# A change to a kernel

A Trainium2 kernel in raw Bass for eight cores. Each change is traced through the code before it is run; then its result is given, and at the end why.

## The inputs

From the reference program:

~~~python
D_MODEL = 1024
BATCH = 32
SEQ = 2048
DEPTH = 1
N_HEADS = 16
N_KV_HEADS = 4
HEAD_DIM = 64
D_ATTN = N_HEADS * HEAD_DIM
D_KV = N_KV_HEADS * HEAD_DIM
WINDOW = 128
BLOCK = 128
KSPAN = BLOCK + 2 * WINDOW
NEG_INF = -1e30
D_CONV = D_MODEL
CONV_WIDTH = 3
N_EXPERTS = 16
CAPACITY_FACTOR = 2
D_FF_EXPERT = 2048
DEEPNORM_ALPHA = (2.0 * DEPTH) ** 0.25
DEEPNORM_BETA = (8.0 * DEPTH) ** -0.25
LN_EPS = 1e-5
IN_SPLITS = (D_ATTN, D_KV, D_KV, D_CONV, D_CONV, D_CONV, D_MODEL, D_MODEL)
D_IN = sum(IN_SPLITS)
SPLIT_IDX = [int(c) for c in np.cumsum(IN_SPLITS)[:-1]]
def setup_inputs(seed: int = 0) -> dict:
    key = jax.random.key(seed)
    ks = jax.random.split(key, 18)
    f32 = jnp.float32
    nrm = lambda k, s: jax.random.normal(k, s, f32)
    L = DEPTH
    col_scale = np.ones((D_IN,), np.float32)
    col_scale[D_ATTN + D_KV:D_ATTN + 2 * D_KV] = DEEPNORM_BETA
    w_in = nrm(ks[3], (L, D_MODEL, D_IN)) * (D_MODEL ** -0.5) * jnp.asarray(col_scale)
    return {
        "x": nrm(ks[0], (BATCH, SEQ, D_MODEL)),
        "ln0_g": 1.0 + 0.02 * nrm(ks[1], (D_MODEL,)),
        "ln0_b": 0.02 * nrm(ks[2], (D_MODEL,)),
        "w_in": w_in,
        "conv_w": nrm(ks[4], (L, CONV_WIDTH, D_CONV)) * (CONV_WIDTH ** -0.5),
        "attn_sink": 0.5 * nrm(ks[5], (L, N_HEADS)),
        "w_attn_o": nrm(ks[6], (L, D_ATTN, D_MODEL)) * (D_ATTN ** -0.5) * DEEPNORM_BETA,
        "w_conv_o": nrm(ks[7], (L, D_CONV, D_MODEL)) * (D_CONV ** -0.5) * DEEPNORM_BETA,
        "w_out": nrm(ks[8], (L, D_MODEL, D_MODEL)) * (D_MODEL ** -0.5) * DEEPNORM_BETA,
        "ln1_g": 1.0 + 0.02 * nrm(ks[9], (L, D_MODEL)),
        "ln1_b": 0.02 * nrm(ks[10], (L, D_MODEL)),
        "w_router": nrm(ks[11], (L, D_MODEL, N_EXPERTS)) * (D_MODEL ** -0.5),
        "w_gate": nrm(ks[12], (L, N_EXPERTS, D_MODEL, D_FF_EXPERT)) * (D_MODEL ** -0.5),
        "w_up": nrm(ks[13], (L, N_EXPERTS, D_MODEL, D_FF_EXPERT)) * (D_MODEL ** -0.5),
        "w_down": nrm(ks[14], (L, N_EXPERTS, D_FF_EXPERT, D_MODEL)) * (D_FF_EXPERT ** -0.5) * DEEPNORM_BETA,
        "ln2_g": 1.0 + 0.02 * nrm(ks[15], (L, D_MODEL)),
        "ln2_b": 0.02 * nrm(ks[16], (L, D_MODEL)),
    }
~~~

## The kernel

This version passes the check below. Parts that the changes do not touch are left out, as marked.

~~~python
import numpy as np
import concourse.bass as bass
import concourse.mybir as mybir
from contextlib import ExitStack
from concourse.bass_utils import run_bass_kernel_spmd
F32 = mybir.dt.float32
BF16 = mybir.dt.bfloat16
I32 = mybir.dt.int32
U32 = mybir.dt.uint32
AF = mybir.ActivationFunctionType
ALU = mybir.AluOpType
D = 1024
SEQ = 2048
NT16 = SEQ // 128
NEXP = 16
CAP = 256
DFF = 2048
ALPHA = 2.0 ** 0.25
EPS = 1e-5
NCORES = 8
WBIG_COLS = 9728
OQ, OKV, OCONV, OE1, OE2, OWO = 0, 1024, 1536, 4608, 6656, 8704
NFS = 7
PPS = 27
def key_blocks(n):
    return [kb for kb in (n - 1, n, n + 1) if 0 <= kb < NT16]
class Program:
    def __init__(self, nseq):
        self.nseq = nseq
        self.steps = []
        self.seen = {}
        self.ordinal = {}
        self.held = {}
        self.bank_of = {}
        self.former = {}
        self.turn = {}
    def take(self, use, bank):
        self.bank_of[use] = bank
        self.former[use] = self.held.get(bank)
        self.held[bank] = use
    def next_bank(self, ring):
        i = self.turn.get(ring, 0)
        self.turn[ring] = i + 1
        return ring[i % len(ring)]
    def put(self, *st):
        k = st[0]
        self.seen[k] = self.seen.get(k, 0) + 1
        self.ordinal[st] = self.seen[k]
        self.steps.append(st)
        if k in ("q", "k", "v"):
            self.take(st + (0,), self.next_bank((0, 1, 2, 3)))
        elif k == "cv":
            self.take(st + (0,), st[4] if st[4] < 2 else 2 + (st[2] * 4 + st[3]) % 2)
        elif k == "p3":
            self.take(st + (0,), st[5])
        elif k == "qk":
            for kbi in range(len(key_blocks(st[2]))):
                self.take(st + (kbi,), self.next_bank((4, 5, 6)))
        elif k in ("pv", "otr", "xtr", "rt"):
            self.take(st + (0,), 7)
        elif k == "wo":
            self.take(st + (0,), 4)
            self.take(st + (1,), 5)
        elif k == "x1t":
            self.take(st + (0,), 6)
    def at(self, *st):
        return self.ordinal[st]
def spread(P, main, side):
    done = 0
    for i, st in enumerate(main):
        P.put(*st)
        upto = (i + 1) * len(side) // len(main)
        while done < upto:
            for x in side[done]:
                P.put(*x)
            done += 1
def order_of_work(nseq):
    P = Program(nseq)
    NJ = 2 * nseq
    def norm_out(s, t):
        return [[("wo", s, t)], [("sm", s, t - 1)] if t % 8 else [], [("ln1b", s, t)], [("x1b", s, t), ("x1t", s, t, 0)],
                [("x1t", s, t, 1)] + ([("zl", s, t + 2)] if t % 8 < 6 else []), [("rt", s, t)], [("ex", s, t)]]
    def norm_in(s, t):
        more = [("xl", s, t + 3)] if t + 3 < NT16 else []
        return [[("ln0", s, t)], [("ln0b", s, t), ("x16", s, t)] + more, [("xtr", s, t)], [("xev", s, t)]]
    def frames(s_out, t_out, s_in, t_in, n):
        side = []
        if s_out is not None:
            side.append([("zl", s_out, t_out), ("zl", s_out, t_out + 1)])
        for j in range(n):
            go = norm_out(s_out, t_out + j) if s_out is not None else None
            gi = norm_in(s_in, t_in + j) if s_in is not None else None
            if go and gi:
                side += [go[0], gi[0], go[1], go[2], gi[1], go[3], gi[2], go[4], gi[3], go[5], go[6]]
            else:
                side += go or gi
        if s_out is not None:
            side.append([("sm", s_out, t_out + n - 1)])
        return side
    def heads(s, n0, n1):
        side = []
        b0, b1 = 4 * n0, 4 * n1
        for b in range(b0, b1 + 3):
            if b < b1:
                side.append([("qk", s, b // 4, b % 4)])
            if b - 2 >= b0 and (b - 2) % 4 == 3:
                side.append([("otr", s, (b - 2) // 4)])
                side.append([("oev", s, (b - 2) // 4)])
            if b0 <= b - 1 < b1:
                side.append([("pv", s, (b - 1) // 4, (b - 1) % 4)])
                side.append([("on", s, (b - 1) // 4, (b - 1) % 4)])
        return side
    def load(p):
        if p < nseq * PPS:
            P.put("wl", p)
    def project(s, h):
        m = []
        for c in range(8):
            m += [("q", s, c, tg) for tg in (2 * h, 2 * h + 1)]
            if h == 1 and c % 4 == 3:
                m.append(("wl", s * PPS + 3 + c // 4))
        for j in range(2):
            m += [("k", s, j, tg) for tg in (2 * h, 2 * h + 1)]
        m += [("v", s, t) for t in range(8 * h, 8 * h + 8)]
        if h == 1:
            m.append(("wl", s * PPS + 5))
        return m
    def convolve(s):
        m = []
        order = [(c, tg) for c in range(8) for tg in range(4)]
        for i, (c, tg) in enumerate(order):
            m.append(("cv", s, c, tg, 0))
            if i > 0:
                m.append(("cy", s) + order[i - 1])
            m.append(("cv", s, c, tg, 1))
            if i > 0:
                m.append(("cvo", s) + order[i - 1])
            m.append(("cv", s, c, tg, 2))
            if tg == 3:
                m.append(("wl", s * PPS + 6 + c))
        return m + [("cy", s) + order[-1], ("cvo", s) + order[-1]]
    def merge(s, h):
        m = []
        for c in range(8):
            for tg in (2 * h, 2 * h + 1):
                m += [("p3", s, h, c, tg, i) for i in range(4)]
            p = s * PPS + 14 + 8 * h + c
            if p < nseq * PPS:
                m.append(("wl", p))
        return m
    for p in range(3):
        load(p)
    for t in range(3):
        P.put("xl", 0, t)
    for g in frames(None, 0, 0, 0, 8):
        for st in g:
            P.put(*st)
    for s in range(nseq):
        spread(P, project(s, 0), frames(s - 1 if s > 0 else None, 8, s, 8, 8))
        P.put("vones", s)
        spread(P, project(s, 1), heads(s, 0, 4))
        spread(P, convolve(s), heads(s, 4, 16))
        for st in merge(s, 0):
            P.put(*st)
        nxt = s + 1 if s + 1 < nseq else None
        if nxt is not None:
            for t in range(3):
                P.put("xl", nxt, t)
        spread(P, merge(s, 1), frames(s, 0, nxt, 0, 8))
    for g in frames(nseq - 1, 8, None, 0, 8):
        for st in g:
            P.put(*st)
    state = {"issued": 0}
    def want(i):
        while state["issued"] < min(NEXP * 8 - 4, i + 3):
            P.put("ml", state["issued"])
            state["issued"] += 1
    P.put("topk")
    for j in range(NJ):
        P.put("gath", 0, j)
    want(1)
    P.put("wdl", 0)
    for j in range(NJ):
        P.put("xgt", 0, j)
    for e in range(NEXP - 1):
        for j in range(NJ):
            P.put("gath", e + 1, j)
        for fg in range(4):
            want(e * 8 + fg * 2)
            want(e * 8 + fg * 2 + 1)
            if e == NEXP - 2:
                P.put("wx", fg)
            for fc in range(4):
                for so in range(0, 256 * nseq, 512):
                    P.put("gu", e, fg * 4 + fc, so)
        want(e * 8 + 8)
        want(e * 8 + 9)
        for j in range(NJ):
            for jj in range(0 if j == 0 else j + 1, min(j + 2, NJ)):
                P.put("xgt", e + 1, jj)
            P.put("dn", e, j)
        P.put("wdl", e + 1)
    last = NEXP - 1
    ready = []
    def one_fin():
        i = ready.pop(0)
        if i % NT16 == 0:
            for m in range(NFS - 3):
                P.put("fl", i + m)
        if i % NT16 + NFS - 3 < NT16:
            P.put("fl", i + NFS - 3)
        if i >= 2:
            P.put("fo", i - 2)
        P.put("fs", i)
        if i >= 1:
            P.put("fc", i - 1)
    for s in range(nseq):
        for f in range(16):
            P.put("gu", last, f, 256 * s)
            if f == 1 and s > 0:
                P.put("dn", last, 2 * s - 2)
                P.put("dn", last, 2 * s - 1)
            if ready and (f >= 8 or ready[0] % NT16 >= 8):
                one_fin()
        if s + 1 < nseq:
            ready += range(s * NT16, (s + 1) * NT16)
    P.put("dn", last, NJ - 2)
    P.put("dn", last, NJ - 1)
    ready += range((nseq - 1) * NT16, nseq * NT16)
    while ready:
        one_fin()
    P.put("fc", nseq * NT16 - 1)
    P.put("fo", nseq * NT16 - 2)
    P.put("fo", nseq * NT16 - 1)
    return P
def build(nseq):
    NT = nseq * SEQ
    NJ = 2 * nseq
    NR = nseq * 16
    NG = NT // 8 // 128
    SOS = list(range(0, 256 * nseq, 512))
    nc = bass.Bass("TRN2", target_bir_lowering=False)
    P = order_of_work(nseq)
    at = P.at
    def din(name, shape, dt=F32):
        return nc.dram_tensor(name, shape, dt, kind="ExternalInput").ap()
    x_d = din("x", [NT, D])
    wbig_d = din("wbig", [D, WBIG_COLS])
    wr_d = din("wr", [128, 8 * 16])
    cw_d = din("cw", [128, 24])
    gb_d = din("gb", [128, 6 * D])
    sink_d = din("sinkb", [128, 16])
    emat_d = din("emat", [128, 3 * 16 * 128])
    ident_d = din("ident", [128, 128])
    ones_d = din("ones16", [16, 16])
    offs_d = din("offs", [64, 1])
    wg_d = din("w_gate", [NEXP, D, DFF])
    wu_d = din("w_up", [NEXP, D, DFF])
    wd_d = din("w_down", [NEXP, DFF, D])
    out_d = nc.dram_tensor("out", [NT, D], F32, kind="ExternalOutput").ap()
    xn_d = nc.dram_tensor("xn_s", [NT, D], F32, kind="Internal").ap()
    x1b_d = nc.dram_tensor("x1b_s", [NT, D], BF16, kind="Internal").ap()
    acc_d = nc.dram_tensor("acc_s", [NT, D], F32, kind="Internal").ap()
    aff_d = nc.dram_tensor("aff_s", [64, SEQ], F32, kind="Internal").ap()
    ctx = ExitStack()
    ctx = ExitStack()
    with ctx:
        def sb(name, shape, dt):
            return ctx.enter_context(nc.sbuf_tensor("s_" + name, shape, dt))
        def sem(name):
            return ctx.enter_context(nc.semaphore(name))
        ctx.enter_context(nc.allow_low_precision("bf16 matmul operands, fp32 accumulate"))
        xnT_t = sb("xnT", [128, 16384], BF16)
        bufQ_t = sb("bufQ", [128, 16384], BF16)
        bufY_t = sb("bufY", [128, 16384], BF16)
        kv_t = sb("kv", [128, 8256], BF16)
        wsl_t = sb("wsl", [128, 3, 4096], BF16)
        wo_t = sb("wo", [128, 8192], BF16)
        W_t = sb("W", [128, 6152], F32)
        sm_t = sb("sm", [16, 384], F32)
        gb01 = sb("gb01", [128, 4, D], F32)
        emat_t = sb("emat", [128, 6144], BF16)
        identb = sb("identb", [128, 128], BF16)
        identf = sb("identf", [128, 128], F32)
        wr_t = sb("wr", [128, 8, 16], F32)
        cw_t = sb("cw", [128, 8, 3], F32)
        esink = sb("esink", [128, 16], F32)
        ones16 = sb("ones16", [16, 16], F32)
        offs_t = sb("offs", [64, 1], F32)
        st_t = sb("stats", [128, 8, 12], F32)
        mv_t = sb("mv", [128, 8, 2], F32)
        rs_t = sb("rstd", [128, 8, 2], F32)
        den_t = sb("den", [128, 2, 8], F32)
        cst_t = sb("consts", [128, 4], F32)
        ps_t = ctx.enter_context(nc.psum_tensor("p_ps", [128, 8, 512], F32))
        xnT = xnT_t[:, :].rearrange("p (c t) -> p c t", c=8)
# ... lines 297 to 314 left out
        def Wf(off, n):
            return W_t[:, off:off + n]
        def Wb(off, n):
            return W_t[:, off:off + n].bitcast(BF16)
        def psb(b):
            return ps_t[:, b, :]
        def ps8b(b):
            return ps_t[:, b, :].bitcast(BF16).rearrange("p (c t) -> p c t", c=8)
        def xin(i):
            return Wf((i % 3) * 1024, 1024)
        def xn16(i):
            return Wb(3072 if i % 2 == 0 else 5632, 512)
        def out_area(i, off, n):
            t = bufQ_t if i % 16 < 8 else bufY_t
            o = (0 if i % 16 < 8 else 8192) + off
            return t[:, o:o + n]
        def zb(i):
            return out_area(i, (i % 2) * 2048, 2048).bitcast(F32)
        def x1T(i):
            return out_area(i, 4096, 2048).bitcast(F32).rearrange("p (c t) -> p c t", c=8)
        def x1b(i):
            return out_area(i, 6144 + (i % 2) * 1024, 1024)
        def merged(h):
            return (kv_t if h == 0 else bufY_t)[:, 0:8192].rearrange("p (c t) -> p c t", c=8)
        def expo(m):
            return Wf((m % 2) * 512, 512)
        def prob(m):
            return Wb(1024 + (m % 6) * 256, 256)
        def yatt(n):
            return Wb(2560 + (n % 2) * 512, 512)
        U0, YT = 3584, 5634
        def gate(i, a):
            return Wf(3584 + (2 * (i % 2) + a) * 512, 512)
        def fin(i):
            q = i % NFS
            if q == 0:
                return Wf(3072, 1024)
            if q < 3:
                return gb01[:, 1 + q, :]
            return bufQ_t[:, 8192 + (q - 3) * 2048:8192 + (q - 2) * 2048].bitcast(F32)
        def last_slot(i):
            if i < 2:
                v = xnT_t[:, i * 4096:(i + 1) * 4096]
            elif i == 2:
                v = emat_t[:, 0:4096]
            else:
                v = wo_t[:, 4096:8192]
            return v.rearrange("p (k f) -> p k f", k=8)
        def hlast(s):
            return bufQ_t[:, (s % 2) * 4096:(s % 2 + 1) * 4096].rearrange("p (c t) -> p c t", c=16)
        def ye(i):
            return Wf(1024 + (i % 2) * 1024, 1024)
# ... lines 367 to 369 left out
        S = {}
# ... lines 371 to 393 left out
        def nth(st):
            if st[0] == "p3":
                return st[1] * 32 + st[2] * 16 + st[3] * 2 + st[4] % 2 + 1
            return st[1] * 32 + st[2] * 4 + st[3] + 1
# ... lines 398 to 415 left out
        def bank(e, use):
            if P.former[use] is not None:
                e.wait_ge(*emptied(P.former[use]))
            return P.bank_of[use]
        def piece_user(p):
            s, i = divmod(p, PPS)
            if i < 2:
                return S["pe_q"], at("q", s, i * 4 + 3, 3)
            if i == 2:
                return S["pe_v"], at("v", s, 15)
            if i < 11:
                return S["pe_cv"], at("cv", s, i - 3, 3, 2)
            h, c = divmod(i - 11, 8)
            return S["pe_p3"], at("p3", s, h, c, 2 * h + 1, 3)
        def slot(p, n):
            return wsl_t[:, p % 3, 0:8 * n].rearrange("p (k f) -> p k f", k=8)
        def piece_in(p):
            return wls[p % 3], 16 * sum(2 if q % PPS >= 11 else 1 for q in range(p % 3, p + 1, 3))
        def mslot(m):
            t = wsl_t[:, m % 4, :] if m % 4 < 3 else wo_t[:, 0:4096]
            return t.rearrange("p (k f) -> p k f", k=8)
        def mpiece_in(m):
            return mls[m % 4], 16 * (m // 4 + 1)
        def group(e, out, pairs):
            n = len(pairs)
            ins = None
            for i, (l, r) in enumerate(pairs):
                ins = e.matmul(out, l, r, start=(i == 0), stop=(i == n - 1))
            return ins
        def pe(e):
            e.wait_ge(S["cst"], 16 * 7)
            e.wait_ge(S["cstw"], 16 * 2)
            for st in P.steps:
# ... lines 449 to 614 left out
                elif k == "dn":
# ... lines 616 to 621 left out
                    if j == 0:
                        e.wait_ge(S["v_gu"], (x + 1) * 16 * len(SOS) if not last else at("gu", x, 15, 0))
                        e.wait_ge(S["wds"], 64 * (x + 1))
                        if last:
# ... lines 626 to 774 left out
        def dve(e):
            n_self = [0]
            def chain(ins):
                ins.then_inc(S["v_self"], 1)
                n_self[0] += 1
            def chained():
                e.wait_ge(S["v_self"], n_self[0])
# ... lines 782 to 785 left out
            e.tensor_tensor(out=esink[:, :], in0=esink[:, :], in1=esink[:, :], op=ALU.add)
            chain(e.tensor_scalar(out=cw_t[:, :, :], in0=cw_t[:, :, :], scalar1=0.5, scalar2=None, op0=ALU.mult))
            chained()
            e.memset(den_t[:, :, :], 0.0).then_inc(S["v_const"], 1)
            for st in P.steps:
# ... lines 791 to 928 left out
                elif k == "topk":
# ... lines 930 to 943 left out
                    chained()
                    e.tensor_scalar(out=idxf, in0=idxf, scalar1=offs_t[0:NR, 0:1], scalar2=None, op0=ALU.add).then_inc(S["v_idf"], 1)
                    e.wait_ge(S["pe_tk"], 1)
                    e.tensor_copy(idxT[:, :, 0:NR], ps_t[:, 1, 0:128].rearrange("p (a c) -> p a c", a=2)[:, :, 0:NR]).then_inc(S["v_idx"], 1)
# ... lines 948 to 967 left out
                elif k == "fs":
# ... lines 969 to 973 left out
                    e.wait_ge(S["a_f"], i + 1)
                    chain(e.tensor_scalar(out=mv_t[:, q, 0:1], in0=st_t[:, q, 0:1], scalar1=1.0 / D, scalar2=None, op0=ALU.mult))
                    chained()
                    chain(e.scalar_tensor_tensor(out=st_t[:, q, 2:3], in0=mv_t[:, q, 0:1], scalar=mv_t[:, q, 0:1], in1=cst_t[:, 0:1], op0=ALU.mult,
# ... lines 978 to 990 left out
        def pool(e):
# ... lines 992 to 998 left out
            for st in P.steps:
# ... lines 1000 to 1052 left out
                elif k == "gath":
# ... lines 1054 to 1061 left out
                    if x >= 2 and j == 0:
                        e.wait_ge(S["pe_xgt"], at("xgt", x - 2, NJ - 1))
                    e.indirect_dma_start(out=xg[:, x % 2, j, :], out_offset=None, in_=x1b_d[:, :],
                                         in_offset=bass.IndirectOffsetOnAxis(ap=idxT[:, half, col:col + 1], axis=0)).then_inc(gas[x % 2], 16)
                elif k == "wdl":
# ... lines 1067 to 1092 left out
                elif k == "dn":
# ... lines 1094 to 1103 left out
                    e.indirect_dma_start(out=acc_d[:, :], out_offset=bass.IndirectOffsetOnAxis(ap=idxT[:, half, col:col + 1], axis=0),
                                         in_=ye(j), in_offset=None, compute_op=ALU.add).then_inc(scs[j % 2], 16)
        def sp(e):
            for dst, src in ((gb01[:, :, :], gb_d[:, 0:4 * D].rearrange("p (a d) -> p a d", a=4)), (identf[:, :], ident_d),
# ... lines 1108 to 1180 left out
def _alibi_table():
    slopes = (2.0 ** (-8.0 * np.arange(1, 17) / 16)).astype(np.float64)
    j = np.arange(128)[:, None]
    i = np.arange(128)[None, :]
    E = np.zeros((128, 3, 16, 128), np.float32)
    for typ, dist in enumerate((128 + i - j, np.abs(i - j), 128 + j - i)):
        valid = dist <= 128
        for h in range(16):
            E[:, typ, h, :] = np.where(valid, np.exp(-slopes[h] * dist), 0.0)
    return E.reshape(128, -1)
def _prep_shared(inp):
# ... lines 1192 to 1218 left out
    gbs = [inp["ln0_g"], inp["ln0_b"], inp["ln1_g"][0], inp["ln1_b"][0], inp["ln2_g"][0], inp["ln2_b"][0]]
    gb = np.concatenate([np.broadcast_to(np.asarray(a, np.float32)[None, :], (128, D)) for a in gbs], axis=1)
    sinkb = np.broadcast_to(np.asarray(inp["attn_sink"], np.float32)[0][None, :], (128, 16))
    sh = {
        "wbig": wbig, "wr": wr_l, "cw": cw_l, "gb": np.ascontiguousarray(gb), "sinkb": np.ascontiguousarray(sinkb),
        "emat": _alibi_table(), "ident": np.eye(128, dtype=np.float32), "ones16": np.ones((16, 16), np.float32),
        "offs": (np.arange(64)[:, None] // 16 * SEQ).astype(np.float32),
        "w_gate": np.ascontiguousarray(np.asarray(inp["w_gate"], np.float32)[0]),
        "w_up": np.ascontiguousarray(np.asarray(inp["w_up"], np.float32)[0]),
# ... lines 1228 to 1230 left out
_NC_CACHE = {}
def kernel(**inputs):
    x = np.asarray(inputs["x"], np.float32)
    B = x.shape[0]
    nseq = B // NCORES
    sh = _prep_shared(inputs)
    if nseq not in _NC_CACHE:
        _NC_CACHE[nseq] = build(nseq)
    nc = _NC_CACHE[nseq]
# ... lines 1240 to 1248 left out
~~~

## The check

Each version is built for the chip and then run in the instruction-level simulator with its race detector on. The run must end, and the outputs must be finite and agree with the reference within bounds. A version can fail by a data race, a semaphore race, a deadlock, NaN or inf, wrong values, a read of memory that it has not written, or a refusal by the build. The simulator fills memory that was never written with NaN and refuses most reads of bytes that still belong to an earlier tile.

## Change 1, to the kernel above

~~~diff
--- before.py
+++ after.py
@@ -87,13 +87,22 @@
         side = []
         if s_out is not None:
             side.append([("zl", s_out, t_out), ("zl", s_out, t_out + 1)])
-        for j in range(n):
-            go = norm_out(s_out, t_out + j) if s_out is not None else None
-            gi = norm_in(s_in, t_in + j) if s_in is not None else None
-            if go and gi:
-                side += [go[0], gi[0], go[1], go[2], gi[1], go[3], gi[2], go[4], gi[3], go[5], go[6]]
-            else:
-                side += go or gi
+        go = [norm_out(s_out, t_out + j) for j in range(n)] if s_out is not None else []
+        gi = [norm_in(s_in, t_in + j) for j in range(n)] if s_in is not None else []
+        if go and gi:
+            for o, i in zip(go, gi):
+                side += [o[0], i[0], o[1], o[2], i[1], o[3], i[2], o[4], i[3], o[5], o[6]]
+        elif gi:
+            for j in range(n + 2):
+                side += [gi[j - 2][3]] if j >= 2 else []
+                side += [gi[j][0]] if j < n else []
+                side += [gi[j - 1][1], gi[j - 1][2]] if 1 <= j <= n else []
+        else:
+            for j in range(n + 1):
+                side += [go[j - 1][2]] if j > 0 else []
+                side += [go[j][0]] if j < n else []
+                side += [go[j - 1][3], go[j - 1][4]] if j > 0 else []
+                side += [go[j - 1][1], go[j - 1][5], go[j - 1][6]] if j > 0 else []
         if s_out is not None:
             side.append([("sm", s_out, t_out + n - 1)])
         return side
~~~

### Trace

1. The diff has one file part with one hunk, inside `frames`.
   - The `go`/`gi` lists are now built first, one entry per tile.
   - With both present, the interleave is textually the old one with `o`, `i` for `go`, `gi`.
   - With only `gi`, three stages are skewed over `n + 2` trips. This touches the order of `ln0`, `ln0b`, `x16`, `xl`, `xtr`, `xev`, and with them `xin`, `xn16`, bank 7 and the statistics slots.
   - With only `go`, the steps are skewed over `n + 1` trips. This touches `wo`, `ln1b`, `x1b`, `x1t`, `zl`, `sm`, `rt`, `ex`, and with them `zb`, `x1T`, `x1b`, banks 4 to 7 and `sm_t`.
   - No instruction, address or tensor is altered; only the order of `P.put` calls changes.

2. Which calls take which arm? With BATCH 32 and eight cores, `nseq` is 4.
   - `frames(None, 0, 0, 0, 8)` and `frames(None, 8, 0, 8, 8)` (project, s=0) take the `gi` arm.
   - `frames(s, 0, nxt, 0, 8)` takes the mixed arm for s=0..2 and the `go` arm for s=3. The final `frames(nseq - 1, 8, None, 0, 8)` takes the `go` arm.
   - In the mixed arm, `zip` yields o[0], i[0], o[1], o[2], i[1], o[3], i[2], o[4], i[3], o[5], o[6], the former order. That arm is unchanged.

3. Does every step still appear exactly once? This matters because `at` raises on a missing step and `seen` feeds semaphore counts.
   - `gi` arm, n=8: `gi[j][0]` for j=0..7; `gi[j-1][1]` and `[2]` for j=1..8; `gi[j-2][3]` for j=2..9. Each covers tiles 0..7 once.
   - `go` arm: `[0]` for j=0..7, and `[1]` to `[6]` through j-1 for j=1..8. Each covers 0..7 once.
   - `side += [group]` appends a list of steps, which is what `spread` iterates. An empty `sm` group is harmless. `spread` ends with `upto = len(side)`, so nothing is dropped.
   - Each kind still visits tiles in ascending order, so every per-kind ordinal keeps its value.

4. The `gi` order by hand.
   - j=0: ln0 0.
   - j=1: ln0 1; ln0b 0, x16 0, xl 3; xtr 0.
   - j=2: xev 0; ln0 2; ln0b 1, x16 1, xl 4; xtr 1.
   - j=5: xev 3; ln0 5; ln0b 4, x16 4, xl 7; xtr 4.
   - j=8: xev 6; ln0b 7, x16 7, xl 10; xtr 7. j=9: xev 7.

5. Does any `ln0` now run ahead of its load, or any load ahead of its readers? `xin(i)` has three slots. ln0 5 needs xl 5, put at j=3 with ln0b 2, two trips earlier. xl 7 overwrites slot 1, tile 4's slot, and is still put after ln0b 4 and x16 4. At j=5, tiles 4, 5 and 6 occupy slots 1, 2 and 0, all distinct. The second call starts with xl 8, 9 and 10 already put by tiles 5 to 7. The three slots carry the skew.

6. Can `x16` overwrite an operand of a pending transpose? `xn16` alternates between word offsets 3072 and 5632. x16 2 at j=3 reuses offset 3072, and xtr 0, its reader, was put at j=1. That is a backward dependency, as before. A tile's cast and its transpose are still adjacent. This closes on order; the printed lines do not show the wait itself.

7. Could bank 7 be reused before evacuation? `self.take(st + (0,), 7)` gives xtr 1 the former use xtr 0, and xev 0 is put at the head of j=2, ahead of xtr 1. A wait on `emptied(P.former[use])` therefore points to an earlier step. If xtr 1 had preceded xev 0, PE would still wait on it, but here the order itself is direct. At s=0 `project` uses banks 0 to 3, so there is no collision with the main stream.

8. ln0 1 now precedes ln0b 0, so two tiles' mean and rstd are alive together. Are they in separate slots? `mv_t`, `rs_t` and `st_t` have eight slots each. Which index `ln0` uses is in the left-out `dve` and `pool` lines. A single index would let tile 1's statistics replace tile 0's before ln0b 0 reads them. The printed lines show room but not the index, so this remains a risk. In the mixed arm wo and ln0 are both open together, so at least those two kinds must already be separate.

9. The `go` order, tiles counted from the call's start (zl 0 and zl 1 come first).
   - j=0: wo 0.
   - j=1: ln1b 0; wo 1; x1b 0, x1t 0 (first half); second half, zl 2; rt 0, ex 0.
   - j=2: ln1b 1; wo 2; x1b 1, x1t 1, zl 3; sm 0; rt 1, ex 1.
   - j=5: ln1b 4; wo 5; x1b 4, x1t 4, zl 6; sm 3; rt 4, ex 4.
   - j=8: ln1b 7; x1b 7, x1t 7; sm 6; rt 7, ex 7; then the appended sm 7.

10. Does wo read `zb` before it is loaded, or zl overwrite it early? wo 5 needs zl 5, put at j=4. zl 6 fills slot 0, which held tile 4, and is put after ln1b 4, x1b 4 and both x1t 4 halves. wo 5 uses slot 1. The two parities are exactly enough, with no forward reference.

11. Banks 4 and 5: wo 5 takes them after ln1b 4, so whether evacuation is counted at wo or at ln1b, the awaited step lies earlier. Had wo 5 come before ln1b 4, a wait counted at ln1b would block; the order avoids it. Bank 6 alternates x1t halves in the old sequence. `x1T` is single, and rt 4 precedes x1t 5, as before.

12. `sm` moves most: sm 3 formerly followed wo 4 and now follows x1t 4. Its input, ex 3, is at j=4, earlier; ex 4, which could overwrite `sm_t`, is later. rt 4 takes bank 7 after sm 3, so a bank-7 use by sm stays inside its old bracket. `put` takes no bank for `sm`; its body is left out. If it used bank 6, x1t 4 would now intervene. In the old order it already sat between a tile's ex and the next rt, which fits bank 7, but this is not proven.

13. Could the engines wait on each other in a cycle? They walk the same `P.steps`, and every dependency traced above points backward. A hidden wait of ln0 t+1 on ln0b t would be the exception. Nothing printed contains one.

14. Weighing: step counts, ordinals, three-slot inputs, double-buffered casts and residuals, and banks 4 to 7 all survive on the visible order. The riskiest new access is ln0 t+1 writing statistics while ln0b t has yet to read its own. The eight-slot `mv_t`/`rs_t` leave room for it, but the index is unseen. Second is sm's unseen bank. The `go` arm keeps ln1b ahead of the next wo, which suits the limited slots. The forecast is a pass, with a race or wrong values from the statistics slot as the main alternative.

Verdict before the run: it passes the check (chance of passing: 71 in 100).

### Result

The version passed the check. It also gave the right result on a Trainium2 chip.

## Why change 1 passed

A near version deadlocked:

~~~text
DeadlockException: Deadlock detected!
simulate(): machine quiescent with 5 timeline(s) still parked — deadlock:
  Core 0: ACT waits for PE, PE waits for ACT.
  Core 0: ACT is stuck at I-38340 (EventSemaphore, just before kernel.py:677): pe_q (Sem101) is 10 and must be >= 11. PE I-273 (Matmult, kernel.py:452) would add 1, but comes 19 instructions after I-254, where PE is stuck; 117 more instructions would add to it.
  Core 0: PE is stuck at I-254 (EventSemaphore, just before kernel.py:465): a_xev (Sem119) is 9 and must be >= 10. ACT I-38343 (Activation, kernel.py:668) would add 1, but comes 3 instructions after I-38340, where ACT is stuck; 54 more instructions would add to it.
[cut]
~~~

From that version to this one:

~~~diff
--- before.py
+++ after.py
@@ -95,7 +95,7 @@
         elif gi:
             for j in range(n + 2):
+                side += [gi[j - 2][3]] if j >= 2 else []
                 side += [gi[j][0]] if j < n else []
                 side += [gi[j - 1][1], gi[j - 1][2]] if 1 <= j <= n else []
-                side += [gi[j - 2][3]] if j >= 2 else []
         else:
             for j in range(n + 1):
~~~

The easiest place to break was bank 7 in the `gi` arm. `elif k in ("pv", "otr", "xtr", "rt"): self.take(st + (0,), 7)` makes each `xtr` the former user of the next, and `bank` makes PE wait on `emptied(P.former[use])`. That bank's emptying is `xev`, by the message's `a_xev`. The rule comes from the code: `xev` of tile t must be put before `xtr` of tile t+1 wherever a main step at which ACT waits for PE, such as a q, may fall between them. `side += [gi[j - 2][3]] if j >= 2 else []` at the head of the trip does that.

The near version put this line last, so tile 10's `xtr` preceded tile 9's `xev`. In `project` for s=0, 28 main steps carry 32 side groups. After the tenth q, `upto` is 11, whose last group is `xtr` 10; the eleventh q follows, then `xev` 9 as group 12. PE stood at `xtr` 10 wanting `a_xev` 10 (it was 9), while ACT wanted `pe_q` 11 (it was 10), which PE would add 19 instructions later.

Tile 9's `xtr` and tile 8's `xev` escaped there: both fell after the seventh q. The first `frames` call has no main steps, so the same order did not stop it.

The trace in hindsight. Step 7 decided it: "xev 0 is put at the head of j=2, ahead of xtr 1" is the ordering that holds. It stopped short of the danger, though. It took the reversed order as a PE wait only, and did not follow `spread` to a q step between `xtr` and `xev`, where the near version deadlocked. Step 14 ranked the statistics slot first instead.

Step 8 (statistics index), step 12 (the bank `sm` uses) and step 6 (the `xn16` wait) rested on left-out lines. The pass, with the race detector on, shows no fault from them in the simulator, and the chip run gave the right result; neither shows which index or bank is used.

To carry over. When side steps are skewed inside `spread`, check for each PSUM bank that the step which empties it is put before the next step that takes it, with main steps allowed to fall between any two side groups.
